# A change to a kernel

A Trainium2 kernel in raw Bass. Each change is traced through the code before it is run; then its result is given, and at the end why.

## The inputs

From the reference program:

~~~python
D_MODEL = 1024
BATCH = 1
SEQ = 512
DEPTH = 2
GRID_W = 64
CTX_LEN = 256
HEAD_DIM = 64
GROUP_W = D_MODEL // 4
N_HEADS = GROUP_W // HEAD_DIM
N_KV_HEADS = N_HEADS // 2
GQ = N_HEADS // N_KV_HEADS
KV_W = N_KV_HEADS * HEAD_DIM
IN_W = 5 * GROUP_W + 2 * (GROUP_W + 2 * KV_W)
SHORT_CONV = 3
CONF_CONV = 31
WINDOW = 128
Q_BLOCK = 128
N_EXPERTS = 16
EXPERT_FF = D_MODEL
CAPACITY_FACTOR = 2
ROPE_THETA = 10000.0
EPS = 1e-6
DEPTH_2 = 1
ROPE_THETA_2 = 500000.0
D_FF = 2816
MLA_HEADS = 8
MLA_Q_RANK = 256
MLA_KV_RANK = 128
MLA_NOPE = 64
MLA_ROPE = 32
MLA_V = 64
MLA_WIDTH = MLA_HEADS * MLA_V
DIFF_HEADS = 4
DIFF_HEAD_DIM = 64
DIFF_ROT = DIFF_HEAD_DIM // 4
DIFF_WIDTH = DIFF_HEADS * 2 * DIFF_HEAD_DIM
IN_SPLITS = (MLA_Q_RANK, MLA_KV_RANK, MLA_ROPE, DIFF_WIDTH, DIFF_WIDTH, DIFF_WIDTH, D_MODEL, D_MODEL)
IN_COLS = sum(IN_SPLITS)
_first_inputs = second_inputs
_narrow_inputs = second_inputs
_drawn_inputs = setup_inputs
def setup_inputs(seed=0):
    out = dict(first_inputs(seed))
    for name, value in second_inputs(seed + 1).items():
        if name != "x":
            out[name + "_2"] = value
    return out
def setup_inputs(seed=0):
    import zlib
    import numpy as np
    out = dict(_drawn_inputs(seed))
    spreads = {}
    factors = {'sink': 8.0,
     'q_norm_g': 8.0,
     'k_norm_g': 8.0,
     'diff_lam_q2_2': 7.208,
     'diff_lam_k2_2': 7.208}
    for name, (base, spread) in spreads.items():
        noise = np.random.default_rng([zlib.crc32(name.encode()), seed]).standard_normal(out[name].shape)
        drawn = base * np.exp(spread * noise) if base else spread * noise
        out[name] = __import__('jax').numpy.asarray(drawn.astype(out[name].dtype))
    for name, factor in factors.items():
        out[name] = (out[name] * factor).astype(out[name].dtype)
    return out
~~~

## The kernel

This version passes the check below. Parts that the changes do not touch are left out, as marked.

~~~python
import itertools
from contextlib import ExitStack
import numpy as np
import concourse.bass as bass
from concourse import mybir
F32 = mybir.dt.float32
U32 = mybir.dt.uint32
I32 = mybir.dt.int32
F32R = mybir.dt.float32r
BF16 = mybir.dt.bfloat16
ALU = mybir.AluOpType
ACT = mybir.ActivationFunctionType
# ... lines 13 to 20 left out
NTOK = SEQ + CTX
# ... lines 22 to 26 left out
EXPERTS = 16
# ... lines 28 to 40 left out
F_CHUNKS = D_FF // P
# ... lines 42 to 46 left out
D_HEADS, D_ROT = 4, 16
# ... lines 48 to 103 left out
        self.tiles = list(range(ST)) if main else list(range(ST, ST + CT))
# ... lines 105 to 110 left out
class ScoreStep:
    def __init__(self, number, group, kt):
        self.number, self.group, self.kt = number, group, kt
        self.first, self.last = kt == group.keys[0], kt == group.keys[-1]
# ... lines 115 to 119 left out
def attention_plan(layer):
# ... lines 121 to 123 left out
    last, taken = {}, {}
    ahead = 2 if layer == 0 else 1
    for number, (kind, g, main) in enumerate(order):
# ... lines 127 to 138 left out
        for kt in group.keys:
# ... lines 140 to 142 left out
            for j in (range(2) if main else [None]):
                b = 2 * (step.number % 2) + (j or 0)
                step.parts.append((j, b, events, last.get(b)))
                last[b] = events
# ... lines 147 to 177 left out
def block_one_stages(a):
# ... lines 179 to 185 left out
    for l in range(LAYERS):
        tiles = ST + CT if l == 0 else ST
# ... lines 188 to 227 left out
        stages.append(Stage(
            "w_out", l, tiles=tiles, bank_uses=[0, 0, 0, 0, tiles, tiles, 0, 0],
            signals=dict(rows_loaded=16 * 3 * (tiles // 2 - 1), sent_by_sp=16 * 2 * (tiles // 2 - 1), projected=2 * tiles, projected_taken=2 * tiles, residual=2 * tiles, out_root=tiles,
                         rows_ready=tiles, x_normed=1, logits=1, rows_stored=16 * tiles,
# ... lines 232 to 242 left out
        for half in range(2):
# ... lines 244 to 252 left out
def block_two_stages(a):
# ... lines 254 to 260 left out
    def ffn(which):
        units = []
        for u in range((F_CHUNKS + 3) // 4):
            last = min(F_CHUNKS, 4 * u + 4) - 1
            for n, name in enumerate(("gate", "up")):
                reader = ("down_read", DOWN_AHEAD - 1) if last == F_CHUNKS - 1 and n == 0 else (2 * (last % 4) + n, last // 4)
                units.append((unit(a[f"ffn{which}_w_{name}_2"], (0, D), (512 * u, 128 * (last + 1))), reader))
# ... lines 268 to 280 left out
    for half in range(2):
# ... lines 282 to 359 left out
def two_blocks_kernel(nc, a, out, stages):
    with ExitStack() as ctx:
# ... lines 362 to 371 left out
        bank = ctx.enter_context(nc.psum_tensor("bank", [P, BANKS, BANK], F32))
# ... lines 373 to 379 left out
        HT = sb("HT", [P, KD, NTOK])
# ... lines 381 to 409 left out
        at = [0]
# ... lines 411 to 481 left out
        at[0] = 2 * LEN_A + 2 * LEN_B
# ... lines 483 to 492 left out
        at[0] = at_probs
# ... lines 494 to 504 left out
        flat_HT = HT[:, :, :].rearrange("p k n -> p (k n)")
# ... lines 506 to 517 left out
        at[0] = 0
# ... lines 519 to 526 left out
        y_rows2 = HT[:, :, SEQ:SEQ + P]
        at[0] = at_y
# ... lines 529 to 534 left out
        at[0] = 0
# ... lines 536 to 547 left out
        at[0] = 0
# ... lines 549 to 559 left out
        probs2 = [spare_rows[:, 0, :, :], spare_rows[:, 1, :, :], HT[:, 0:4, SEQ + P:NTOK]]
        probs2T = [spare_rows[:, 2, :, :], spare_rows[:, 3, :, :], HT[:, 4:8, SEQ + P:NTOK]]
# ... lines 562 to 596 left out
        def out_operands(st, n):
            k = OUT_SPLIT[0]
            if n < 2 or n >= 6:
# ... lines 600 to 602 left out
                return out_rows(pair, lo, hi), out_y_low[:, ks, lo:hi], HT[:, ks, lo:hi]
# ... lines 604 to 663 left out
        def tile_cols(t):
            return slice(t * P, t * P + P)
        block = ctx.enter_context(nc.Block())
        @block.sync
        def _(sp):
# ... lines 669 to 677 left out
            def load_ada(first, last):
                for n in range(first, last):
# ... lines 680 to 690 left out
            for stage in stages:
# ... lines 692 to 745 left out
                sp.wait_ge(sem["logits"], projected.at("logits", 1))
# ... lines 747 to 763 left out
        def _(pe):
# ... lines 765 to 855 left out
            def join_two(st):
                up, last = stage_behind(st), ST - 1
                for t in range(ST):
                    sums_and_last(st, t)
                for i in range(last):
                    turn_row(st, i, join_rows[:, i, :], (2 * i, 2 * i + 1))
                pe.wait_ge(sem["h_taken"], st.at("h_taken", last))
                for n in range(2):
                    pe.wait_ge(sem["w_split"], up.at("w_split", n + 1))
                    up_columns(up, 0, n, slice(0, last * P), None)
                    if n == 0:
                        turn_row(st, last, join_rows[:, last, :], (2 * last, 2 * last + 1))
                pe.wait_ge(sem["h_taken"], st.at("h_taken", ST))
                for n in range(2):
                    up_columns(up, 0, n, tile_cols(last), sem[f"full{n}"])
# ... lines 871 to 901 left out
            def qkv(st):
# ... lines 903 to 911 left out
                def project(i, use, lo, hi):
                    b = 2 * (i % 3)
                    pe_may_fill(pe, st, b, use)
                    for j in range(2):
                        pe_wait_unit(pe, st.first_unit + j)
                        w = slot_of(st.first_unit + j).rearrange("p (k n) -> p k n", k=KD)
                        product(bank[:, b + j, lo:hi], [(HT[:, k, tile_cols(i)], w[:, k, lo:hi]) for k in range(KD)],
# ... lines 919 to 926 left out
            def attend(st):
# ... lines 928 to 993 left out
                def mix(one):
# ... lines 995 to 997 left out
                    ends = one.last and group.kind == 1
# ... lines 999 to 1012 left out
                    if group.kind == 0 and one.last:
# ... lines 1014 to 1016 left out
                            pe.matmul(bank[:, 6 + j, 0:n], sink_sel[0:HD + 1, HD * j:HD * j + P], rows[0:HD + 1, j, 0:n],
                                      start=False, stop=True).then_inc(sem["mixed"], 1)
                ahead = 2 if st.layer == 0 else 1
                for group in groups[:ahead]:
                    for unit in group.units:
                        row_scores(unit)
                turn_shift(groups[0])
                scores(groups[0].steps[0])
                if ahead == 2:
                    turn_shift(groups[1])
                for group in groups:
                    units = group.later.units if group.later else []
                    for n, one in enumerate(group.steps):
                        lo, hi = group.rows_at[n:n + 2]
                        if n + 1 < len(group.steps):
                            scores(group.steps[n + 1])
                            first = min(lo + 1, hi) if group.main else hi
                            for unit in units[lo:first]:
                                row_scores(unit)
                        if n == group.shift_step and group.main:
                            turn_shift(group.later)
                        if n + 1 == len(group.steps) and group.number + 1 < len(groups):
                            scores(groups[group.number + 1].steps[0])
                        if n == group.shift_step and not group.main:
                            turn_shift(group.later)
                        mix(one)
                        if group.main:
                            for unit in units[lo + 1:hi]:
                                row_scores(unit)
            def project_part(st, i, j, ks):
                b = 2 * (i % 2)
                pe_wait_unit(pe, st.first_unit + j)
                w = slot_of(st.first_unit + j).rearrange("p (k n) -> p k n", k=KD)
                for k in ks:
                    pairs = [(HT[:, k, tile_cols(i)], w[:, k, :])]
                    if k in OUT_SPLIT:
                        n = k - OUT_SPLIT[0]
                        y_part, w_part = out_rows(n // 2, i * P, i * P + P)[:, n % 2, :], out_w_high[:, n, 512 * j:512 * j + 512]
                        pairs = [(y_part, w_part), (y_part, low_of(st.first_unit + j)[:, k, :]), (out_y_low[:, k, tile_cols(i)], w_part)]
                    for y, part in pairs:
                        mm = pe.matmul(bank[:, b + j, :], y, part, start=(k == OUT_WHOLE[0]), stop=(k == OUT_LATE[-1]))
                return mm
            def conv_out(st):
                parts = [(0, SEQ)] + ([(SEQ, NTOK)] if st.layer == 0 else [])
                out_stage = stage_behind(st)
                def mean(n, source):
                    pe_may_fill(pe, st, 6, n)
                    for q, (lo, hi) in enumerate(parts):
                        product(bank[:, 6 + q, 0:hi - lo], [(mean_of[:, :], s[:, lo:hi]) for s in source],
                                sem["full6"] if q == len(parts) - 1 else None)
                mean(0, [HT[:, 2, :], HT[:, 3, :]])
                for i in range(2):
                    project_part(out_stage, i, 0, OUT_WHOLE)
                pe.wait_ge(sem["squared"], st.at("squared", 2))
                mean(1, [u_sq[:, 0, :], u_sq[:, 1, :]])
                for j in range(2):
                    if j:
                        for i in range(2):
                            project_part(out_stage, i, j, OUT_WHOLE)
                    pe.wait_ge(sem["w_split"], st.at("w_split", 2 * j + 4))
                    for i in range(2):
                        project_part(out_stage, i, j, OUT_SPLIT)
            def w_out(st):
                tiles = st.facts["tiles"]
                last = tiles - 1
                def project_half(i, j):
                    if i >= 2 and j == 0:
                        pe.wait_ge(sem["projected_taken"], st.at("projected_taken", 2 * (i - 1)))
                    if i == 2 and j == 0:
                        pe.wait_ge(sem["w_split"], st.at("w_split", 0))
                    if i >= 2:
                        project_part(st, i, j, OUT_WHOLE)
                        project_part(st, i, j, OUT_SPLIT)
                    project_part(st, i, j, OUT_LATE).then_inc(sem["projected"], 1)
                def turn_half(i, half):
                    pe.wait_ge(sem["residual"], st.at("residual", 2 * i + half + 1))
                    pe_may_fill(pe, st, 4 + half, i)
                    for c in range(4):
                        mm = pe.transpose(bank[:, 4 + half, tile_cols(c)], X[:, i, tile_cols(4 * half + c)], ident[:, :])
                    mm.then_inc(sem[f"full{4 + half}"], 1)
                def logits(i, half):
                    pe.wait_ge(sem[f"free{4 + half}"], at_bank(st, 4 + half, i))
                    for k in range(4 * half, 4 * half + 4):
                        mm = pe.matmul(bank[:, 6, i * EXPERTS:(i + 1) * EXPERTS], HT[:, k, tile_cols(i)],
                                       router_of[:, i // ST, 0, k, :], start=k == 0, stop=k == KD - 1)
                    if i == last and half:
                        mm.then_inc(sem["logits"], 1)
                def shifts():
                    for row in range(tiles // 2 - 1):
                        product(bank[:, 6, P + row * EXPERTS:P + row * EXPERTS + EXPERTS],
                                [(mean_of[:, :], router_of[:, row, 1, k, :]) for k in range(KD)])
                for i in range(2):
                    for j in range(2):
                        project_half(i, j)
                for i in range(last):
                    if i:
                        project_half(i + 1, 0)
                    for half in range(2):
                        turn_half(i, half)
# ... lines 1116 to 1129 stand in the diff
                pe.wait_ge(sem["affinity"], st.at("affinity", 1))
                pe_may_fill(pe, st, 1, 0)
                for u in range(2):
                    mm = pe.transpose(bank[0:lanes, 1, tile_cols(u)], aff_lanes[:, u, 0:lanes], ident[:, :])
                mm.then_inc(sem["full1"], 1)
                pe.wait_ge(sem["ranked"], st.at("ranked", 1))
                pe_may_fill(pe, st, 3, 0)
                turned = [(n, pair_at[0:EXPERTS, n, :]) for n in ((0, 1, 2, 3) if both else (0, 1, 2))]
                turned += [(4 + n, pair_gate[0:EXPERTS, n, :]) for n in range(2 if both else 1)]
                for n, rows in turned:
                    mm = pe.transpose(bank[:, 3, EXPERTS * n:EXPERTS * n + EXPERTS], rows, ident[0:EXPERTS, 0:EXPERTS])
                mm.then_inc(sem["full3"], 1)
            def experts(st):
                both = st.facts["both"]
                def turn_rows(half, count):
                    pe.wait_ge(sem[f"gathered{half}"], count)
                    rows = xs[:, half, :].rearrange("p (g n) -> p g n", g=2)
                    out_ = bank[:, TURN_BANKS[st.layer], :].rearrange("p (q c g n) -> p q c g n", q=4, c=2, g=2)
                    for g in range(2):
                        for c in range(2):
                            mm = pe.transpose(out_[:, :, c, g, :], rows[:, g, c::2], ident[:, :])
                    mm.then_inc(sem["x_full"], 1)
                    if both:
                        out_ = bank[:, 1, 0:256].rearrange("p (q c n) -> p q c n", q=4, c=2)
                        for c in range(2):
                            mm = pe.transpose(out_[:, :, c, :], xs_c[:, half, c:256:2], ident[:, :])
                        mm.then_inc(sem["c_full"], 1)
                def wait_piece(i, e):
                    pe.wait_ge(sem[f"piece{i}"], st.at(f"piece{i}", 16 * (e // 2 if i >= 8 else e) + 16))
                def columns(w, j):
                    return w.rearrange("p (q j n) -> p q j n", q=4, j=4)[:, :, j, :]
                def gate_up(e, q):
                    for n in range(2):
                        w = piece_of(st, 2 * q + n)
                        wait_piece(2 * q + n, e)
                        for c in range(2):
                            k = 2 * q + c
                            for g in range(2):
                                for j in range(4):
                                    mm = pe.matmul(bank[32 * j:32 * j + 32, 2 + n, 256 * g:256 * g + 256],
                                                   xT[:, 64 * k + 32 * g:64 * k + 32 * g + 32], columns(w[:, c, :], j),
                                                   start=(k == 0 and g == 0), stop=(k == KD - 1 and g == 1))
                    if both:
                        for n in range(2):
                            w = piece_of(st, 2 * q + n)
                            for c in range(2):
                                k = 2 * q + c
                                for j in range(4):
                                    mm = pe.matmul(bank[32 * j:32 * j + 32, 4, 256 * n:256 * n + 256],
                                                   xT_c[:, 32 * k:32 * k + 32], columns(w[:, c, :], j),
                                                   start=(k == 0 and n == 0), stop=(k == KD - 1 and n == 1))
                    mm.then_inc(sem["gu_read"], 1)
                def down(e, half):
                    for q in range(4):
                        w = piece_of(st, 8 + 4 * half + q)
                        wait_piece(8 + 4 * half + q, e)
                        for c in range(2):
                            for j in range(4):
                                h, lo = j // 2, 32 * (j % 2)
                                mm = pe.matmul(bank[32 * j:32 * j + 32, 5, :], actT[half][:, 2 * q + c, lo:lo + 32],
                                               w[:, c, 512 * h:512 * h + 512],
                                               start=(q == 0 and c == 0), stop=(q == 3 and c == 1))
                        if both:
                            for c in range(2):
                                for h in range(2):
                                    j = 2 * c + h
                                    mm = pe.matmul(bank[32 * j:32 * j + 32, 6, :], actT_c[half][:, 2 * q + c, :],
                                                   w[:, c, 512 * h:512 * h + 512], start=(q == 0), stop=(q == 3))
                        mm.then_inc(sem["d_read"], 1)
                def may_gate_up(e):
                    for name in ("silu_x", "act_x") + (("silu_ctx", "act_c") if both else ()):
                        pe.wait_ge(sem[name], st.at(name, 0) + e)
                    for name in ("x_done",) + (("c_done",) if both else ()):
                        pe.wait_ge(sem[name], st.at(name, 1) + e)
                def spread_tiles(e, first):
                    for t in (first, first + 1):
                        n = ST * e + t
                        if t == 0:
                            pe.wait_ge(sem["spread_ready"], st.at("spread_ready", e + 1))
                            pe.wait_ge(sem["y_x"], st.at("y_x", e + 1))
# ... lines 1210 to 1303 left out
            def latent_in(st):
# ... lines 1305 to 1314 left out
                for i in range(ST):
                    b = 4 + i % 2
                    pe_may_fill(pe, st, b, i // 2)
                    product(bank[:, b, 0:LATENT], [(HT[:, k, tile_cols(i)], w[:, k, :]) for k in range(KD)], sem[f"full{b}"])
# ... lines 1319 to 1362 left out
            def project_diff(st, i, j, k):
# ... lines 1364 to 1368 left out
                mm = pe.matmul(bank[:, j, :], HT[:, k, tile_cols(i)], w[:, k, :], start=(k == 0), stop=(k == KD - 1))
# ... lines 1370 to 1447 left out
            def project(st):
                up, last = stage_behind(st), ST - 1
# ... lines 1450 to 1459 left out
                for i in range(last):
                    pe.wait_ge(sem[f"free{2 * i}"], at_bank(st, 2 * i, 0))
                for n in range(2):
                    pe.wait_ge(sem["w_split"], up.at("w_split", n + 1))
                    up_columns(up, 0, n, slice(0, last * P), None)
                    if n == 0:
                        turn_row(st, last, tail_rows[:, last, :], (2 * last, 2 * last + 1))
                pe.wait_ge(sem[f"free{2 * last}"], at_bank(st, 2 * last, 0))
                for n in range(2):
                    up_columns(up, 0, n, tile_cols(last), sem[f"full{n}"])
# ... lines 1470 to 1479 left out
        def _(act):
# ... lines 1481 to 1492 left out
            def high_columns(st, c):
                unit = st.first_unit + c // 4
                act.wait_ge(sem[f"loaded{unit % SLOTS}"], landings(unit))
                act.activation(in_chunk_high[st.layer][:, c % IN_RING[st.layer], :, :], in_columns(slot_of(unit), c), ACT.Copy)\
# ... lines 1497 to 1499 left out
            def ada(st):
                def take(i):
                    b = 2 * (i % 3)
                    act.wait_ge(sem[f"full{b}"], at_bank(st, b, i // 3))
                    act.activation(HT[:, 0:4, tile_cols(i)], bank[:, b, :].rearrange("p (k n) -> p k n", k=4),
                                   ACT.Copy).then_inc(sem[f"free{b}"], 1)
# ... lines 1506 to 1514 left out
                for n in range(2 * KD):
                    k, (lo, hi) = in_part(n)
                    act.wait_ge(sem["in_modulated"], own.at("in_modulated", n + 1))
                    act.activation(in_hT_high[0][:, k, lo:hi], HT[:, k, lo:hi], ACT.Copy).then_inc(sem["in_high"], 1)
            def join(st):
# ... lines 1520 to 1525 left out
                for k in range(KD):
                    act.wait_ge(sem[f"free{k}"], at_bank(st, k, 0))
                    act.activation(in_hT_high[1][:, k, 0:SEQ], HT[:, k, 0:SEQ], ACT.Copy).then_inc(sem["in_high"], 1)
# ... lines 1529 to 1533 left out
            def context_taken(st, t):
                act.wait_ge(sem[f"full{JOIN_BANK}"], at_bank(st, JOIN_BANK, t - ST))
                for k in range(4):
                    ins = modulated(HT[:, k, tile_cols(t)], bank[:, JOIN_BANK, tile_cols(k)], 1, 1, k)
                ins.then_inc(sem[f"free{JOIN_BANK}"], 1)
            def take_high(st, i, banks):
                for half in range(2):
                    act.wait_ge(sem["turned_full"], st.at("turned_full", 2 * i + half + 1))
                    act.activation(hT_high[:, 4 * half:4 * half + 4, tile_cols(i)],
                                   bank[:, banks[half], :].rearrange("p (k n) -> p k n", k=4), ACT.Copy).then_inc(sem["h_high"], 1)
# ... lines 1544 to 1555 left out
            def conv_in(st):
                banks = st.facts["banks"]
                parts = st.facts["parts"]
                for c in range(CONV_COLS // P):
# ... lines 1560 to 1564 left out
                    for part in range(parts if what in (0, 1, 4) else 0):
# ... lines 1566 to 1570 left out
                        dst, func = {0: (conv_a_gate[:, half, lo:hi], ACT.Copy),
                                     1: (conv_a_in[:, half, start:start + hi - lo], ACT.Copy),
# ... lines 1573 to 1578 left out
            def qkv(st):
                def take_values(i):
                    b = 2 * (i % 3)
                    for kind in range(2):
                        ins = act.activation(V_ext[:, i, kind, HD:5 * HD].rearrange("p (g n) -> p g n", g=2)[:, :, 0:HD],
                                             bank[:, b + kind, 384:512].rearrange("p (g n) -> p g n", g=2), ACT.Copy)
                    return ins
                def take_turned(i):
                    keys_only = st.layer == 1 and i >= ST
                    q_ext = Q_ext(st.layer)
                    for kind in range(2):
# ... lines 1590 to 1592 left out
                        for g in range(2):
                            rows = slice(HD * g, HD * g + HD)
                            if not keys_only:
                                act.activation(q_ext[0:HD, kind, 2 * g:2 * g + 2, tile_cols(i)], turned[rows, 0:2, :], ACT.Copy)
                            ins = act.activation(K_ext[0:HD, kind, g, tile_cols(i)], turned[rows, 2, :], ACT.Copy)
                        ins.then_inc(sem[f"free{b}"], 1)
                if st.layer == 0:
                    act.activation(mask_ident[:, :], ident[:, :], ACT.Copy)
                    act.activation(mask_band[:, :, :], band[:, :, :], ACT.Copy)
                for i in range(ST + CT):
# ... lines 1603 to 1608 left out
                    ins = act.activation(z[:, :, lo:384], bank[:, b:b + 2, lo:384], ACT.Copy)
# ... lines 1610 to 1622 left out
            def attend(st):
                groups = st.facts["groups"]
                q_ext = Q_ext(st.layer)
                def take_shift(group):
# ... lines 1627 to 1636 left out
                    act.activation(q_ext[HD:HD + 1, group.kind, group.heads:group.heads + 2, group.queries[0]:group.queries[1]],
                                   bank[0:1, 4:6, 0:n], ACT.Copy).then_inc(sem["shift_done"], 1)
                def round_operands(group):
                    kind, g = group.kind, group.g
                    act.activation(k_round[st.layer][0:HD + 1, kind, g, :], K_ext[0:HD + 1, kind, g, :], ACT.Copy)                       .then_inc(sem["rounded"], 1)
                    act.activation(q_round[st.layer][0:HD + 1, kind, 2 * g:2 * g + 2, :], q_ext[0:HD + 1, kind, 2 * g:2 * g + 2, 0:SEQ],
                                   ACT.Copy).then_inc(sem["rounded"], 1)
                def take_outcome(group):
# ... lines 1645 to 1648 left out
                    for j in range(2):
                        y, sums = slice(HD * j, HD * j + HD), slice(HD * (1 - j), HD * (1 - j) + HD)
                        act.wait_ge(sem["mixed"], st.at("mixed", 2 * group.number + 1 + j))
                        act.activation(total[y, 0:n], bank[sums, 6 + j, 0:n], ACT.Copy).then_inc(sem["mixed_taken"], 1)
                        act.activation(HT[y, 4 + 2 * group.kind + group.g, cols], bank[y, 6 + j, 0:n], ACT.Copy)                           .then_inc(sem["mixed_taken"], 1)
                def make_taps():
                    made = 0
                    for part, (lo, hi) in enumerate([(0, SEQ)] + ([(SEQ, NTOK)] if st.layer == 0 else [])):
                        for k in range(TAPS_B):
# ... lines 1658 to 1660 left out
                            act.activation(products[:, made % 4, 0:hi - lo], conv_b_in[:, 0, at_k:at_k + hi - lo], ACT.Copy,
                                           scale=conv_b_w[:, st.layer, 0, k:k + 1]).then_inc(sem["tap_made"], 1)
                            made += 1
                            yield
                def exponentials(one):
                    for j, b, event, previous in one.parts:
                        act.wait_ge(sem["score_full"], st.at("score_full", event + 1))
                        wait_read(previous)
                        n = one.hi - one.lo if one.group.main else SEQ
                        act.activation(probT[:, b, 0:n], bank[:, b, 0:n], ACT.Exp, scale=HD ** -0.5).then_inc(sem["prob_ready"], 1)
                reads, mixes = {}, {}
                read = mixed = 0
                for group in groups:
                    for one in group.steps:
                        for j, b, event, previous in one.parts:
                            if one.last and group.kind == 1:
                                mixed += 1 if group.main else 2
                                mixes[event] = mixed
                            else:
                                read += 1
                                reads[event] = read
                    if group.kind == 0:
                        mixed += 2
                def wait_read(event):
                    if event in mixes:
                        act.wait_ge(sem["mixed"], st.at("mixed", mixes[event]))
                    elif event is not None:
                        act.wait_ge(sem["prob_read"], st.at("prob_read", reads[event]))
                ahead = 2 if st.layer == 0 else 1
                ready_taps = make_taps()
                to_round = [group for group in groups if group.main]
                round_operands(to_round.pop(0))
                take_shift(groups[0])
                round_operands(to_round.pop(0))
                if ahead == 2:
                    take_shift(groups[1])
                done = 0
                for group in groups:
                    for n, one in enumerate(group.steps):
                        exponentials(one)
                        if n == 0 and group.number:
                            take_outcome(groups[group.number - 1])
                        if n == group.shift_step:
                            take_shift(group.later)
                        if n == 1 and to_round and group.main:
                            round_operands(to_round.pop(0))
                        done += len(one.parts)
                        if done > 8:
                            for _ in one.parts:
                                next(ready_taps, None)
                            if st.layer == 0 and n % 2 and group.main:
                                next(ready_taps, None)
                for _ in ready_taps:
                    pass
                take_outcome(groups[-1])
            def conv_out(st):
                n = NTOK if st.layer == 0 else SEQ
                out_stage = stage_behind(st)
                def out_high(step_of):
                    if step_of in (2, 4):
                        unit = out_stage.first_unit + step_of // 2 - 1
                        act.wait_ge(sem[f"loaded{unit % SLOTS}"], landings(unit))
                    high, _, whole = out_operands(out_stage, step_of)
                    act.activation(high, whole, ACT.Copy).then_inc(sem["w_high"], 1)
                out_high(0)
                out_high(1)
                for c in range(2):
                    if c == 0:
                        act.wait_ge(sem["centered"], st.at("centered", 1))
                    else:
                        act.wait_ge(sem["free6"], at_bank(st, 6, 0))
                    act.activation(u_sq[:, c, 0:n], HT[:, 2 + c, 0:n], ACT.Square).then_inc(sem["squared"], 1)
                for step_of in (2, 3):
                    out_high(step_of)
                act.wait_ge(sem["full6"], at_bank(st, 6, 1))
                act.activation(u_rstd[:, 0:n], bank[:, 6:8, :].rearrange("p b n -> p (b n)")[:, 0:n], ACT.Sqrt, bias=eps[:, :]).then_inc(sem["free6"], 1)
                for step_of in range(4, OUT_STEPS[st.layer]):
                    out_high(step_of)
                for c in range(2):
                    act.wait_ge(sem["normed"], st.at("normed", c + 1))
                    act.activation(HT[:, 2 + c, 0:n], HT[:, 2 + c, 0:n], ACT.Silu, bias=conv_vec[:, 2, st.layer, c:c + 1],
                                   scale=conv_vec[:, 1, st.layer, c:c + 1])
            def w_out(st):
                tiles = st.facts["tiles"]
                def take_turned(i):
                    act.wait_ge(sem["full4"], at_bank(st, 4, i))
                    act.activation(HT[:, 0:4, tile_cols(i)], bank[:, 4, :].rearrange("p (k n) -> p k n", k=4), ACT.Copy)\
                       .then_inc(sem["free4"], 1)
                for i in range(tiles):
                    if i == tiles - 1:
                        take_turned(i - 1)
                        take_turned(i)
                    act.wait_ge(sem["residual"], st.at("residual", 2 * i + 2))
                    step(act.activation(junk[:, :], X[:, i, :], ACT.Square, accum_out=small[:, i:i + 1]))
                    act.activation(small[:, 8 + i:9 + i], small[:, i:i + 1], ACT.Sqrt, bias=eps[:, :],
                                   scale=1.0 / D).then_inc(sem["out_root"], 1)
                    if 0 < i < tiles - 1:
                        take_turned(i - 1)
                step(act.activation(junk[:, 0:1], eps[:, :], ACT.Exp))
            def route(st):
                act.wait_ge(sem["logits_taken"], st.at("logits_taken", 1))
                v = aff[:, 0:st.facts["tiles"], :]
                act.activation(v, v, ACT.Exp).then_inc(sem["logit_exp"], 1)
            def experts(st):
                both = st.facts["both"]
                def take(e):
                    act.wait_ge(sem["c_full"], st.at("c_full", 1) + e)
                    act.activation(xT_c, bank[:, 1, 0:256], ACT.Copy).then_inc(sem["c_done"], 1)
                def silu(e):
                    act.wait_ge(sem["gu_read"], st.at("gu_read", 4) + e * 4)
                    if not (isinstance(e, int) and e == 0):
                        act.wait_ge(sem["act_x"], st.at("act_x", 0) + e)
                    act.activation(gate_x[st.layer], bank[:, 2, :], ACT.Silu).then_inc(sem["silu_x"], 1)
                    if both:
                        if not (isinstance(e, int) and e == 0):
                            act.wait_ge(sem["act_c"], st.at("act_c", 0) + e)
                        act.activation(gate_c[:, 0:256], bank[:, 4, 0:256], ACT.Silu).then_inc(sem["silu_ctx"], 1)
                def outcome(e):
                    act.wait_ge(sem["d_read"], st.at("d_read", 4) + e * 4)
                    if not (isinstance(e, int) and e == 0):
                        act.wait_ge(sem["y_c"], st.at("y_c", 0) + e)
                    act.activation(y_high[0:64, :], bank[64:P, 6, :], ACT.Copy).then_inc(sem["y_high"], 1)
                def turn(e):
                    silu(e + 1)
                    if both and not (isinstance(e, int) and e + 2 >= EXPERTS):
                        take(e + 2)
                    if both:
                        outcome(e)
                if both:
                    take(0)
                silu(0)
                if both:
                    take(1)
                turn(0)
                with act.Fori(0, EXPERT_PAIRS) as pair:
                    for h in range(2):
                        turn(pair * 2 + (1 + h))
                for e in range(2 * EXPERT_PAIRS + 1, EXPERTS - 2):
                    turn(e)
                if both:
                    outcome(EXPERTS - 2)
                silu(EXPERTS - 1)
                step(act.activation(junk[:, 0:1], eps[:, :], ACT.Sqrt))
                if both:
                    outcome(EXPERTS - 1)
            def angles(st):
                act.wait_ge(sem["lam_sum"], st.at("lam_sum", 1))
                act.activation(lam[:, 0:2], lam[:, 0:2], ACT.Exp).then_inc(sem["lam_exp"], 1)
                act.wait_ge(sem["angles"], st.at("angles", 1))
                act.activation(cos2[:, :, :], cos2[:, :, :], ACT.Sin)
                act.activation(sin2[:, :, :], sin2[:, :, :], ACT.Sin).then_inc(sem["sines"], 1)
            def split_up(st, g):
                c, n = g // 2, g % 2
                unit = st.first_unit + 2 * (c // 4) + n
                act.wait_ge(sem[f"loaded{unit % SLOTS}"], landings(unit))
                if g >= SPLIT_RING:
                    act.wait_ge(sem[f"full{g % BANKS}"], at_bank(st, g % BANKS, g // BANKS - 1))
                act.activation(chunk_high[:, g % SPLIT_RING, :, :], ffn_columns(slot_of(unit), c), ACT.Copy)\
                    .then_inc(sem["w_high"], 1)
            def ffn_up(st):
                if st.layer == 1:
                    for g in (2, 3):
                        split_up(st, g)
                for c in range(F_CHUNKS):
                    b = 2 * (c % 4)
                    for g in (2 * c + 4, 2 * c + 5):
                        if g < 2 * F_CHUNKS:
                            split_up(st, g)
                    if c == F_CHUNKS - 1:
                        for k in range(DOWN_AHEAD):
# ... lines 1831 to 1838 left out
            def split_down(st, k):
                unit = st.first_unit + k // 4
                act.activation(down_rows(st, k), ffnT[:, k, :], ACT.Copy)
                act.wait_ge(sem[f"loaded{unit % SLOTS}"], landings(unit))
                act.activation(down_weights(k), slot_of(unit)[:, k % 4 * D:k % 4 * D + D], ACT.Copy)\
                    .then_inc(sem["w_high"], 1)
            def ffn_down(st):
# ... lines 1846 to 1852 left out
                if st.layer == 1:
                    for t, half in itertools.product(range(ST), range(2)):
                        act.wait_ge(sem["turned_full"], st.at("turned_full", 2 * t + half + 1))
                        act.activation(HT[:, 4 * half:4 * half + 4, tile_cols(t)],
                                       bank[:, ST * half + t, :].rearrange("p (k n) -> p k n", k=4), ACT.Copy)
# ... lines 1858 to 1867 left out
            def latent_in(st):
                def take(i):
                    b = 6 + i % 2
                    act.wait_ge(sem[f"full{b}"], at_bank(st, b, i // 2))
                    for c in range(3):
                        ins = act.activation(latentT[:, c, tile_cols(i)], bank[:, b, tile_cols(c)], ACT.Copy,
# ... lines 1874 to 1887 left out
            def latent_qk(st):
                def take(i):
                    for b, dst in ((4, q_latT), (5, q_latT), (6, k_latT), (7, k_latT)):
                        act.wait_ge(sem[f"full{b}"], at_bank(st, b, i))
                        act.activation(dst[0:L_QK, 4 * (b % 2):4 * (b % 2) + 4, tile_cols(i)],
                                       bank[0:L_QK, b, :].rearrange("p (h n) -> p h n", h=4), ACT.Copy)\
# ... lines 1894 to 1899 left out
            def split_merge(st, c, m):
# ... lines 1901 to 1908 left out
                act.activation(merge_high[turn % 4][:, :, :], w[:, :, tile_cols(c % 4)], ACT.Copy).then_inc(sem["w_high"], 1)
            def attend_two(st):
# ... lines 1911 to 1924 left out
                def take_probs(p):
                    qt, (b, use) = units[p][1], plan.turned[p]
                    act.wait_ge(sem[f"full{b}"], at_bank(st, b, use))
                    act.activation(probs2T[p % 3][:, 0:qt + 1, :], bank[:, b, 0:qt * P + P].rearrange("p (c n) -> p c n", n=P), ACT.Copy)\
                        .then_inc(sem[f"free{b}"], 1)
                def take_values(i):
                    act.wait_ge(sem["full2"], at_bank(st, 2, i))
                    act.activation(v_diff[:, i, :], bank[:, 2, :], ACT.Copy).then_inc(sem["free2"], 1)
# ... lines 1933 to 1940 left out
                def take_turned(what, i, use):
                    act.wait_ge(sem["full3"], at_bank(st, 3, use))
                    if what == "y":
                        kind, qt, h, _ = units[2 * i]
                        chunk = h // 2 if kind == 0 else 4 + h
                        act.activation(yT[:, chunk, tile_cols(qt)], bank[:, 3, 0:P], ACT.Copy).then_inc(sem["free3"], 1)
                    else:
                        dst = q_diffT if what == "q" else k_diffT
                        act.activation(dst[:, :, tile_cols(i)], bank[:, 3, :].rearrange("p (h n) -> p h n", h=4), ACT.Copy)\
                            .then_inc(sem["free3"], 1)
                first, last = plan.first_pair[0], plan.first_pair[-1] + D_HEADS
                for step_ in range(plan.steps):
# ... lines 1953 to 1958 left out
                    if step_ % 2 and first <= (step_ - 5) // 2 < last:
# ... lines 1960 to 1962 left out
                    if step_ == plan.merge_step:
                        b, use = plan.sums[last - 1]
# ... lines 1965 to 1968 left out
            def merge(st):
                def rows(source, x):
                    for k in range(KD):
                        act.activation(mergeT_high[source][:, k, :], x[:, k, 0:SEQ], ACT.Copy).then_inc(sem["rows_high"], 1)
                rows(0, HT)
# ... lines 1974 to 1991 left out
            for st in stages:
# ... lines 1993 to 2000 left out
                act.activation(done_mark[:, 0:1], eps[:, :], ACT.Copy).then_inc(sem["scalar_finished"], 1)
        @block.vector
        def _(dve):
# ... lines 2004 to 2042 left out
            def take_low_in(st, n):
                k, (lo, hi) = in_part(n)
                dve.wait_ge(sem["in_high"], st.at("in_high", n + 1))
                dve.tensor_tensor(in_hT_low[:, k, lo:hi], HT[:, k, lo:hi], in_hT_high[st.layer][:, k, lo:hi].bitcast(F32), ALU.subtract)\
# ... lines 2047 to 2052 left out
            def ada(st):
                def take(i):
                    b = 2 * (i % 3) + 1
                    dve.wait_ge(sem[f"full{b}"], at_bank(st, b, i // 3))
                    dve.tensor_copy(HT[:, 4:8, tile_cols(i)], bank[:, b, :].rearrange("p (k n) -> p k n", k=4))\
# ... lines 2058 to 2075 left out
                for n in range(2 * KD):
                    k, (lo, hi) = in_part(n)
                    modulated(HT[:, k, lo:hi], HT[:, k, lo:hi], 0, n // KD, k).then_inc(sem["in_modulated"], 1)
# ... lines 2079 to 2086 left out
            def join(st):
# ... lines 2088 to 2094 left out
                for k in range(KD):
                    dve.wait_ge(sem[f"full{k}"], at_bank(st, k, 0))
                    modulated(HT[:, k, 0:SEQ], bank[:, k, :], 1, 0, k).then_inc(sem[f"free{k}"], 1)
# ... lines 2098 to 2106 left out
            def context_taken(st, t):
                dve.wait_ge(sem[f"full{JOIN_BANK + 1}"], at_bank(st, JOIN_BANK + 1, t - ST))
                for k in range(4, KD):
                    ins = modulated(HT[:, k, tile_cols(t)], bank[:, JOIN_BANK + 1, tile_cols(k - 4)], 1, 1, k)
# ... lines 2111 to 2229 left out
            def attend(st):
# ... lines 2231 to 2259 left out
                def taps(chunk, part):
                    lo, hi = (0, SEQ) if part == 0 else (SEQ, NTOK)
                    start = part * (SEQ + 2 * PAD_B)
                    dst = HT[:, 2 + chunk, lo:hi]
# ... lines 2264 to 2274 left out
                def outcome(group):
# ... lines 2276 to 2279 left out
                    y = HT[:, 4 + 2 * group.kind + group.g, cols]
# ... lines 2281 to 2296 left out
            def conv_out(st):
# ... lines 2298 to 2306 left out
                for c in range(2):
                    ins = dve.tensor_tensor(HT[:, 2 + c, 0:n], HT[:, 2 + c, 0:n], flat_bank[:, 6 * BANK:6 * BANK + n], ALU.subtract)
# ... lines 2309 to 2315 left out
                for c in range(2):
                    dve.tensor_tensor(HT[:, 2 + c, 0:n], HT[:, 2 + c, 0:n], u_rstd[:, 0:n], ALU.mult)\
# ... lines 2318 to 2320 left out
            def w_out(st):
                tiles, ring = st.facts["tiles"], h_ring.shape[1]
# ... lines 2323 to 2325 left out
                def take_turned(i):
                    dve.wait_ge(sem["full5"], at_bank(st, 5, i))
                    dve.tensor_copy(HT[:, 4:8, tile_cols(i)], bank[:, 5, :].rearrange("p (k n) -> p k n", k=4))\
# ... lines 2329 to 2359 left out
            def route(st):
                tiles = st.facts["tiles"]
# ... lines 2362 to 2364 left out
                dve.wait_ge(sem["logits"], st.at("logits", 0))
                logits = bank[:, 6, 0:tiles * EXPERTS].rearrange("p (t e) -> p t e", e=EXPERTS)
                v = aff[:, 0:tiles, :]
                step(dve.tensor_tensor(v, logits, per_row(small[:, 16:16 + tiles], tiles, EXPERTS), ALU.mult))
# ... lines 2369 to 2714 left out
            def merge(st):
# ... lines 2716 to 2720 left out
                rows(0, HT)
# ... lines 2722 to 2767 left out
        def _(pool):
# ... lines 2769 to 2799 left out
            def take_low_in(st, n):
                k, (lo, hi) = in_part(n)
                pool.wait_ge(sem["in_high"], st.at("in_high", n + 1))
                pool.tensor_tensor(in_hT_low[:, k, lo:hi], HT[:, k, lo:hi], in_hT_high[st.layer][:, k, lo:hi].bitcast(F32), ALU.subtract)\
# ... lines 2804 to 2828 left out
            def attend(st):
                l = st.layer
                parts = [(0, SEQ)] + ([(SEQ, NTOK)] if l == 0 else [])
                for part, (lo, hi) in enumerate(parts):
                    n = hi - lo
                    start = part * (SEQ + 2 * PAD_A)
                    for c in range(2):
                        dst = HT[:, c, lo:hi]
# ... lines 2837 to 2847 left out
                for part, (lo, hi) in enumerate(parts):
                    dst = HT[:, 2, lo:hi]
# ... lines 2850 to 2878 left out
                tiles, ring = st.facts["tiles"], h_ring.shape[1]
# ... lines 2880 to 2894 left out
                tokens = st.facts["tiles"] * P
# ... lines 2896 to 3044 left out
~~~

## The check

Each version is built for the chip and then run in the instruction-level simulator with its race detector on. The run must end, and the outputs must be finite and agree with the reference within bounds. A version can fail by a data race, a semaphore race, a deadlock, NaN or inf, wrong values, a read of memory that it has not written, or a refusal by the build. The simulator fills memory that was never written with NaN and refuses most reads of bytes that still belong to an earlier tile.

## Change 1, to the kernel above

~~~diff
--- before.py
+++ after.py
@@ -1116,14 +1116,16 @@
                     if i:
                         for half in range(2):
                             logits(i - 1, half)
+                        if i + 1 == last:
+                            for half in range(2):
+                                logits(i, half)
+                            turn_half(last, 0)
                         project_half(i + 1, 1)
                     else:
                         shifts()
-                for half in range(2):
-                    logits(last - 1, half)
-                for half in range(2):
-                    turn_half(last, half)
-                    logits(last, half)
+                logits(last, 0)
+                turn_half(last, 1)
+                logits(last, 1)
             def route(st):
                 both = st.facts["tiles"] > ST
                 lanes = C_LANE + EXPERTS if both else HALF_LANE + EXPERTS
~~~

### Trace

1. The diff, hunk by hunk, all in the PE half of `w_out`.
   - Added under `if i + 1 == last`: `logits(i, 0)` and `logits(i, 1)` for tile last-1, then `turn_half(last, 0)`. They stand ahead of `project_half(i + 1, 1)`. They touch bank 6 (logits), bank 4 (turned rows), free4, free5, full4 and residual.
   - Removed after the loop: `logits(last - 1, half)` and the two-half loop over tile `last`. Left there: `logits(last, 0)`, `turn_half(last, 1)`, `logits(last, 1)`.

2. Are the calls still complete? Layer 0 has tiles=6, last=5, taking the printed HT columns 0:SEQ as four tiles plus two of context; layer 1 has last=3. For last=5: i=0 gives turn(0) and shifts. i=1 gives project(2,0), turn(1), logits(0), project(2,1). i=4 gives project(5,0), turn(4), logits(3), logits(4), turn(5,0), project(5,1). The tail gives logits(5,0), turn(5,1), logits(5,1). Every call occurs once, and the `logits` increment still sits on the final matmul. Counts close.

3. Do the bank 6 groups break? `start=k == 0` clears the bank's bits. The order is (3,0),(3,1),(4,0),(4,1), then (5,0),(5,1), with only a bank 5 transpose between the last two. No other start falls inside an open group. Bank 6 closes.

4. Does `turn_half(5, 0)` wait on something not yet produced? It waits residual for `2 * 5 + 0 + 1` = 11. `project_half(5, 0)` already gave projected its 11th increment, while the 12th comes later. The printed stage signals count `projected=2 * tiles` and `residual=2 * tiles`, one per half, so 11 can be met if VectorE works half by half. Its residual loop is left out.

5. Are the frees reachable before project(5,1)? `logits(4, 0)` waits free4 for use 4. ScalarE at i=5 runs `take_turned(i - 1)` before its wait for residual 12, so free4 comes. `logits(4, 1)` waits free5 from VectorE's `take_turned(4)`; where that call stands relative to residual of (5,1) is in omitted lines. If it followed that residual, PE would hang here. The printed lines do not decide it.

6. Is bank 4 safe for the earlier fill? `pe_may_fill(pe, st, 4 + half, i)` at use 5 follows the free of use 4, on which logits(4,0) also waited. Bank 4 is distinct from the projection's banks `b = 2 * (i % 2)`, here 2 and 3. That closes.

7. What does signalling full4 for tile 5 release? ScalarE at i == tiles - 1 runs `take_turned(i - 1)` and then `take_turned(i)`. The second does `act.wait_ge(sem["full4"], at_bank(st, 4, i))` and then writes `HT[:, 0:4, tile_cols(i)]`, that is chunks 0 to 3 of columns 640:768. It waits for no projected count; the residual wait for 12 comes after it.

8. Who still reads those bytes? `project_half(5, 1)` calls `project_part` with OUT_WHOLE, OUT_SPLIT and OUT_LATE. For a k outside OUT_SPLIT the operand is `HT[:, k, tile_cols(i)]`, the same columns. The chunk lists are left out, but conv_out's Silu writes HT chunks 2 and 3 after that stage's early projections, so w_out must read them late from HT. Those chunks lie inside 0:4.

9. Is there an order between that write and those reads? Before the change, project(5,1) stood ahead of turn(5,0). The Trainium skill's TensorE page says matmuls start and complete in program order, so full4 on the later transpose covered the reads. Now full4 is raised by `turn_half(last, 0)`, and the matmuls of project(5,1) come after it on PE. PE has no wait on free4 between the two; the next is in `logits(5, 0)`, after the reads. ScalarE and PE are therefore free to touch HT chunks 0:4 of tile 5 together. The suspicion holds: PE reads race the ScalarE write, and a late read takes normalisation-input rows in place of mixed outputs.

10. Does layer 1 escape? With last=3, the ScalarE branch again runs take_turned(3) on full4 alone, and project(3,1) reads columns 384:512 after it. The fault is the same.

11. The tail: turn_half(5,1) waits residual 12, which follows project(5,1), so full5 comes after both projections. Only the half-0 move is exposed.

12. Weighing: the unordered HT access follows from printed lines on both sides. A hang at free5 depends on an unseen VectorE order and would come first if real. Wrong values would be a consequence of the race. The forecast is a data race on HT, with a hang as the second possibility.

Verdict before the run: it fails with a data race (chance of passing: 4 in 100).

### Result

The version failed with a data race.

~~~text
RaceCondition: Single-core race (core 0)
WRITE(HT) without proper synchronization with prior op READ(HT) which is PE instruction #1521, but this WRITE is only synchronized with PE instructions through #1520.
Prior Instruction I-2671 :  PE Matmult wait:S[loaded3]>=16 out=[dt.float32@bank_set+1536:[[4096, 128], [1, 512]]] in=[dt.float32@slots_set+12288:[[16384, 128], [1, 512]], dt.float32@HT_set+640:[[6144, 128], [1, 128]]] start_tensor_calc=True stop_tensor_calc=False tile_size=(128, 128) tile_position=(0, 0) 
Current Instruction I-17608 : ACT Activation wait:S[full4]>=14 out=[dt.float32@HT_set+640:[[6144, 128], [768, 4], [1, 128]]] in=[dt.float32@bank_set+2048:[[4096, 128], [1, 512]], 0, 1, 0] func=ActivationFunctionType.Copy  update:S[free4]++1
~~~

## Trying a fix

Step 9 holds: PE #1521 reads `HT` at 640 for bank 3 in `project_half(5, 1)`; ACT's `full4` wait (14) orders its write only behind #1520. The repair has ScalarE await all `2 * tiles` counts of `projected` before `take_turned(i)`, leaving the PE order untouched.

~~~diff
--- before.py
+++ after.py
@@ -1752,4 +1752,5 @@
                     if i == tiles - 1:
                         take_turned(i - 1)
+                        act.wait_ge(sem["projected"], st.at("projected", 2 * tiles))
                         take_turned(i)
                     act.wait_ge(sem["residual"], st.at("residual", 2 * i + 2))
~~~

The last `projected` increment follows every matmul reading tile `last`, so both layers gain the missing order. PE needs `free4` of that tile only after `project_half(last, 1)`, so the wait closes no cycle. The message's PE read lies beyond `logits(4, 1)`, so layer 0 did not hang at `free5`. The remaining risk is a semaphore race on `projected`, unlikely since PE makes all its increments, or a second fault behind the first. Chance of passing: 90 in 100.

The patched version passed the check.

The run confirms that the wait on `projected` orders the write behind the last tile's projections, and that neither a hang nor a semaphore race follows; the patched version was not run on a chip. The last `projected` increment does not follow every matmul reading tile `last`: it follows the projections, while the matmuls of `logits(last, half)` read `HT` there later, behind `free4` and `free5`, and are meant to see the new rows. That the wait closes no cycle rested also on left-out lines, such as `pe_wait_unit` and the weight loads; the finished run settles it. It cures the fault and keeps the change's PE order. It gives up the overlap of ScalarE's half-0 copy with `project_half(last, 1)`. By the code, moving `turn_half(last, 0)` behind that projection would also do, but that takes back part of the change and was not run.

## Why change 1 failed

A semaphore raised by a compute instruction covers what its engine completed before it, and nothing issued later. That follows from the message and the code; the Trainium skill's overview adds that engines run in parallel and synchronise only through semaphores. Before the change `project_half(last, 1)` stood ahead of the half-0 transposes, so `full4` covered its reads. On a chip ACT could overwrite projection inputs, giving wrong sums (not run).

The trace in hindsight. The forecast was right; steps 7 to 9 decided it. Step 8 inferred late HT reads from the Silu on chunks 2 and 3 because the chunk lists are left out; the message names chunk 0, inside the same 0:4 write. Step 5's possible hang at `free5` rested on left-out VectorE lines. The patched version keeps the same PE order and leaves VectorE alone, so its finished run settles that there is no hang. Step 4's residual 11 is settled likewise. Step 10's layer 1 race follows from the same code, but no message names it.

To carry over. When an instruction that raises a semaphore is moved ahead of another on its engine, follow the signal to its consumer and check what that consumer touches: it may be an operand or the output of the instruction just overtaken. The semaphore no longer covers that instruction, so some other order has to.
